# A change to a kernel

A Trainium2 kernel in Tile. Each change is traced through the code before it is run; then its result is given, and at the end why.

## The inputs

From the reference program:

~~~python
D_MODEL = 1024
BATCH = 1
SEQ = 1024
DEPTH = 2
N_MIXERS = 2
N_GLA = (DEPTH + 1) // 2
N_DIFF = DEPTH // 2
GLA_HEADS = 4
GLA_DK = D_MODEL // 2
GLA_DV = D_MODEL
GLA_HK = GLA_DK // GLA_HEADS
GLA_HV = GLA_DV // GLA_HEADS
GLA_GATE_RANK = 16
GLA_TAU = 16.0
GLA_CHUNK = 64
DIFF_HEADS = 8
DIFF_HEAD_DIM = D_MODEL // (2 * DIFF_HEADS)
Q_BLOCK = 128
D_FF = -(-8 * D_MODEL // (3 * 256)) * 256
NORM_EPS = 1e-6
SUBLN_EPS = 1e-5
kernel_name = "hybrid_gla_diffattn_swiglu"
_drawn_inputs = setup_inputs
def setup_inputs(seed: int = 0) -> dict:
    key = jax.random.key(seed)
    ks = jax.random.split(key, 20)
    D = D_MODEL
    def w(k, shape, fan_in):
        return jax.random.normal(k, shape, jnp.float32) * fan_in ** -0.5
    def gain(k, shape):
        return 1.0 + 0.02 * jax.random.normal(k, shape, jnp.float32)
    gla_in_w = 2 * GLA_DK + 2 * GLA_DV
    return {
        "x": jax.random.normal(ks[0], (BATCH, SEQ, D), jnp.float32),
        "gla_w_in": w(ks[1], (N_GLA, D, gla_in_w), D),
        "gla_w_gate_a": w(ks[2], (N_GLA, D, GLA_GATE_RANK), D),
        "gla_w_gate_b": w(ks[3], (N_GLA, GLA_GATE_RANK, GLA_DK), GLA_GATE_RANK),
        "gla_b_gate": 0.1 * jax.random.normal(ks[4], (N_GLA, GLA_DK), jnp.float32),
        "gla_norm": gain(ks[5], (N_GLA, GLA_HV)),
        "gla_w_out": w(ks[6], (N_GLA, GLA_DV, D), GLA_DV),
        "diff_w_in": w(ks[7], (N_DIFF, D, 3 * D), D),
        "diff_lam_q1": 0.1 * jax.random.normal(ks[8], (N_DIFF, DIFF_HEAD_DIM), jnp.float32),
        "diff_lam_k1": 0.1 * jax.random.normal(ks[9], (N_DIFF, DIFF_HEAD_DIM), jnp.float32),
        "diff_lam_q2": 0.1 * jax.random.normal(ks[10], (N_DIFF, DIFF_HEAD_DIM), jnp.float32),
        "diff_lam_k2": 0.1 * jax.random.normal(ks[11], (N_DIFF, DIFF_HEAD_DIM), jnp.float32),
        "diff_norm": gain(ks[12], (N_DIFF, 2 * DIFF_HEAD_DIM)),
        "diff_w_out": w(ks[13], (N_DIFF, D, D), D),
        "norm_mixer": gain(ks[14], (DEPTH, D)),
        "norm_ffn": gain(ks[15], (DEPTH, D)),
        "ffn_w_in": w(ks[16], (DEPTH, D, 2 * D_FF), D),
        "ffn_w_out": w(ks[17], (DEPTH, D_FF, D), D_FF),
        "norm_final": gain(ks[18], (D,)),
    }
def setup_inputs(seed=0):
    import zlib
    import numpy as np
    out = dict(_drawn_inputs(seed))
    spreads = {}
    factors = {'gla_norm': 3.797,
     'diff_lam_k1': 8.0,
     'diff_lam_q2': 8.0,
     'diff_norm': 6.419,
     'norm_ffn': 2.761,
     'norm_final': 2.902}
    for name, (base, spread) in spreads.items():
        noise = np.random.default_rng([zlib.crc32(name.encode()), seed]).standard_normal(out[name].shape)
        drawn = base * np.exp(spread * noise) if base else spread * noise
        out[name] = __import__('jax').numpy.asarray(drawn.astype(out[name].dtype))
    for name, factor in factors.items():
        out[name] = (out[name] * factor).astype(out[name].dtype)
    return out
~~~

## The kernel

This version passes the check below. Parts that the changes do not touch are left out, as marked.

~~~python
import math
from contextlib import ExitStack
import concourse.bass as bass
import concourse.tile as tile
from concourse import mybir
from concourse._compat import with_exitstack
F32 = mybir.dt.float32
F32R = mybir.dt.float32r
BF16 = mybir.dt.bfloat16
U8 = mybir.dt.uint8
AF = mybir.ActivationFunctionType
ALU = mybir.AluOpType
AX = mybir.AxisListType
P = 128
S = 1024
D = 1024
KD = D // P
NH = 2
HT = S // NH
GH = 4
CPH = HT // P
DH = 8
DFT = 22
KS = 3
LEVELS = (64, 32, 16, 8, 4, 2, 1)
LAMBDA_INIT = 0.8 - 0.6 * math.exp(-0.3 * 1)
def merge(main, filler):
    if not main:
        return list(filler)
    out, done = [], 0
    n, k = len(main), len(filler)
    for i, f in enumerate(main):
        out.append(f)
        upto = (i + 1) * k // n
        out.extend(filler[done:upto])
        done = upto
    return out
def emit(steps):
    for f in steps:
        f()
@with_exitstack
def trunk_kernel(ctx: ExitStack, tc: tile.TileContext, xT, gin, gv, ga, gb, gout,
                 din, dv, dout, fin, fout, vecs, lamv, outT):
    nc = tc.nc
    mm = nc.tensor.matmul
    const = ctx.enter_context(tc.tile_pool(name="const", bufs=1))
    xpool = ctx.enter_context(tc.tile_pool(name="xpool", bufs=1))
    hpool = ctx.enter_context(tc.tile_pool(name="hpool", bufs=1))
    tmp = ctx.enter_context(tc.tile_pool(name="tmp", bufs=2))
    ident = const.tile([P, P], F32, name="ident")
    identb = const.tile([P, P], BF16, name="identb")
    ones = const.tile([P, P], F32, name="ones")
    cmask = const.tile([P, P], BF16, name="cmask")
    vec = const.tile([P, 48], F32, name="vec")
    neglam = const.tile([P, 1], F32, name="neglam")
    gdiff = const.tile([P, 1], F32, name="gdiff")
    eps6 = const.tile([P, 1], F32, name="eps6")
    eps5 = const.tile([P, 1], F32, name="eps5")
    xt = [[xpool.tile([P, HT], F32, name=f"x{k}_{s}") for s in range(NH)] for k in range(KD)]
    for s in range(NH):
        for k in range(KD):
            nc.sync.dma_start(out=xt[k][s], in_=xT[k * P:(k + 1) * P, s * HT:(s + 1) * HT])
    nc.scalar.dma_start(out=vec, in_=vecs)
    nc.vector.memset(ones, 1.0)
    nc.vector.memset(eps6, 1e-6)
    nc.vector.memset(eps5, 1e-5)
    nc.gpsimd.affine_select(out=ident, in_=ones, pattern=[[-1, P]], base=0, channel_multiplier=1,
                            compare_op=ALU.is_equal, fill=0.0)
    nc.vector.tensor_copy(out=identb, in_=ident)
    nc.vector.memset(cmask, 0.0)
    nc.gpsimd.affine_select(out=cmask, in_=cmask, pattern=[[-1, P]], base=0, channel_multiplier=1,
                            compare_op=ALU.is_ge, fill=-1e30)
    dots = const.tile([P, 2], F32, name="dots")
    def lam_consts():
        lamb = tmp.tile([P, HT], F32, name="sq", bufs=2)[:, :256].rearrange("p (a b) -> p a b", a=4)
        nc.scalar.dma_start(out=lamb, in_=lamv.partition_broadcast(P))
        pr = tmp.tile([P, HT], F32, name="sq", bufs=2)[:, :128].rearrange("p (a b) -> p a b", a=2)
        for i in range(2):
            nc.vector.tensor_tensor(out=pr[:, i, :], in0=lamb[:, 2 * i, :], in1=lamb[:, 2 * i + 1, :], op=ALU.mult)
        nc.vector.reduce_sum(out=dots, in_=pr, axis=AX.X)
        nc.scalar.activation(out=dots, in_=dots, func=AF.Exp)
        nc.vector.tensor_tensor(out=neglam, in0=dots[:, 1:2], in1=dots[:, 0:1], op=ALU.subtract)
        nc.vector.tensor_scalar(out=neglam, in0=neglam, scalar1=-LAMBDA_INIT, scalar2=None, op0=ALU.add)
        nc.vector.tensor_scalar(out=gdiff, in0=vec[:, 42:43], scalar1=1.0 - LAMBDA_INIT, scalar2=None,
                                op0=ALU.mult)
    wp = {}
    def load_w(src):
        raw = wp["pool"].tile([P, 1024], F32, name="wraw", bufs=2)
        hi = wp["pool"].tile([P, 1024], F32R, name="whi")
        lo = wp["pool"].tile([P, 1024], F32R, name="wlo")
        nc.sync.dma_start(out=raw, in_=src)
        nc.scalar.copy(out=hi, in_=raw)
        tmp_last["w"] = nc.vector.tensor_tensor(out=lo, in0=raw, in1=hi.bitcast(F32), op=ALU.subtract).ins
        return hi, lo
    def split(hi, lo, src):
        ins = nc.scalar.copy(out=hi, in_=src)
        nc.vector.tensor_tensor(out=lo, in0=src, in1=hi.bitcast(F32), op=ALU.subtract)
        return ins
    def mm3(ps, ahi, alo, bhi, blo, start, stop):
        mm(ps, ahi, bhi, start=start, stop=False)
        mm(ps, ahi, blo, start=False, stop=False)
        mm(ps, alo, bhi, start=False, stop=stop)
    gemm_ps = {}
    tmp_last = {}
    def exp_ln_table():
        return tc.keep_in_program_order(nc.scalar.preload_act_table_set("natural_log_exp_and_others"))
    def scratch(name):
        return tmp.tile([P, HT], F32, name=name, bufs=2 if name == "sq" else 1)
    def rstd_of(sqsum, n, eps, pspool, tag, rs=None, t=None):
        ps = pspool.tile([P, HT], F32, name="ps_n", tag=tag)
        mm(ps, ones, sqsum, start=True, stop=True)
        rs = rs or scratch("rs")
        t = t or scratch("sq")
        nc.scalar.activation(out=rs, in_=ps, func=AF.Ln, scale=1.0 / n, bias=eps6 if eps == 1e-6 else eps5)
        tmp_last["rs"] = nc.scalar.activation(out=rs, in_=rs, func=AF.Exp, scale=-0.5).ins
        nc.vector.scalar_tensor_tensor(out=t, in0=ps, scalar=n * eps, in1=rs, op0=ALU.add, op1=ALU.mult)
        nc.vector.scalar_tensor_tensor(out=t, in0=t, scalar=-0.5 / n, in1=rs, op0=ALU.mult, op1=ALU.mult)
        nc.vector.scalar_tensor_tensor(out=rs, in0=t, scalar=1.5, in1=rs, op0=ALU.add, op1=ALU.mult)
        return rs
    def rms_stats(s, rs=None):
        acc = tmp.tile([P, HT], F32, name="sqacc", bufs=1)
        for k in range(KD):
            if k == 0:
                nc.scalar.activation(out=acc, in_=xt[k][s], func=AF.Square)
            else:
                sq = tmp.tile([P, HT], F32, name="sq", bufs=2)
                nc.scalar.activation(out=sq, in_=xt[k][s], func=AF.Square)
                tmp_last["sq"] = nc.vector.tensor_tensor(out=acc, in0=acc, in1=sq, op=ALU.add).ins
        return rstd_of(acc, D, 1e-6, gemm_ps["pool"], "psA", rs)
    hh = [[None] * NH for _ in range(KD)]
    hl = [[None] * NH for _ in range(KD)]
    def norm_h(gcol, s):
        rs = rms_stats(s)
        for k in range(KD):
            t = tmp.tile([P, HT], F32, name="sq", bufs=2)
            nc.vector.scalar_tensor_tensor(out=t, in0=xt[k][s], scalar=vec[:, gcol + k:gcol + k + 1],
                                           in1=rs, op0=ALU.mult, op1=ALU.mult)
            hh[k][s] = hpool.tile([P, HT], F32R, name=f"hh{k}_{s}")
            hl[k][s] = hpool.tile([P, HT], F32R, name=f"hl{k}_{s}")
            split(hh[k][s], hl[k][s], t)
    def h_of(s):
        return [hh[k][s] for k in range(KD)], [hl[k][s] for k in range(KD)]
    def proj_half(w, s, ps):
        hi, lo = w
        for k in range(KD):
            mm3(ps, hi[:, k * P:(k + 1) * P], lo[:, k * P:(k + 1) * P], hh[k][s], hl[k][s],
                k == 0, k == KD - 1)
    def proj_group(items, s):
        for k in range(KD):
            for (hi, lo), ps in items:
                mm3(ps, hi[:, k * P:(k + 1) * P], lo[:, k * P:(k + 1) * P], hh[k][s], hl[k][s],
                    k == 0, k == KD - 1)
    def out_half(wts, acts, s, m, pool=None):
        pool = pool or gemm_ps["pool"]
        ps = pool.tile([P, HT], F32, name="psA")
        n = len(wts)
        for i, ((hi, lo), (ah, al)) in enumerate(zip(wts, acts)):
            mm3(ps, hi[:, m * P:(m + 1) * P], lo[:, m * P:(m + 1) * P], ah, al, i == 0, i == n - 1)
        nc.vector.tensor_tensor(out=xt[m][s], in0=xt[m][s], in1=ps, op=ALU.add)
    with ExitStack() as pc:
        gp = pc.enter_context(tc.tile_pool(name="gp", bufs=1))
        wp["pool"] = pc.enter_context(tc.tile_pool(name="wpool0", bufs=4))
        psB = pc.enter_context(tc.tile_pool(name="psB", bufs=5, space=bass.MemoryType.PSUM))
        psA = pc.enter_context(tc.tile_pool(name="psA", bufs=3, space=bass.MemoryType.PSUM))
        gemm_ps["pool"] = psA
        with tc.issue_after(nc.scalar.preload_act_table_set("natural_log_exp_and_others").ins):
            norm_h(0, 0)
        spare = {"s": None, "i": 0}
        def work():
            if spare["s"] is None:
                return gp.tile([P, HT], F32, name="u", bufs=5)
            i = spare["i"] = (spare["i"] + 1) % 22
            if i >= 16:
                return gp.tile([P, HT], F32, name="u", bufs=5)
            return hpool.tile([P, HT], F32, name="u", tag=f"h{'hl'[i % 2]}{i // 2}_{spare['s']}")
        gbt = gp.tile([P, 512], F32, name="gbt")
        nc.scalar.dma_start(out=gbt, in_=gb)
        attn = [gp.tile([P, HT], F32, name=f"attn{i}") for i in range(2)]
        g1 = [gp.tile([P, HT], F32, name=f"g1_{s}") for s in range(NH)]
        umat = gp.tile([P, P], F32, name="umat")
        masks = {}
        tl = {}
        def gate1(s):
            w = load_w(ga)
            ps = psA.tile([P, HT], F32, name="psA")
            proj_half(w, s, ps)
            nc.vector.tensor_copy(out=g1[s], in_=ps)
            nc.vector.memset(g1[s][32:33, :], 1.0)
        def build_masks():
# ... lines 190 to 194 left out
            for m in LEVELS + (0,):
# ... lines 196 to 198 left out
                mk = gp.tile([P, n], U8, name=f"mask{m}")
# ... lines 200 to 210 left out
        def qk_out(which, u, ps):
            t = gp.tile([P, HT], F32, name=which, bufs=2)
            if which == "q":
                nc.scalar.mul(t, ps, 128 ** -0.5)
            else:
                nc.scalar.copy(out=t, in_=ps)
            tl[which, u] = t
        def norm_late():
            with tc.issue_after(tl["done", GH - 2].ins):
                norm_h(0, 1)
        def qkv_steps(u):
            s, h = divmod(u, GH)
            steps = []
            def qk(which, idx):
                w = load_w(gin[idx])
                ps = psA.tile([P, HT], F32, name="psA")
                proj_half(w, s, ps)
                qk_out(which, u, ps)
            def vstep(t, c):
                if t == 0:
                    c["w"] = [load_w(gv[h, i]) for i in range(2)]
                if t % 2 == 0:
                    c["ps"] = psA.tile([P, HT], F32, name="psA")
                    tl["v", u, t // 2] = gp.tile([P, 2, 256], F32, name=f"v{t // 2}", bufs=2)
                ps = c["ps"][:, (t % 2) * 256:(t % 2 + 1) * 256]
                o = t * P
                for k in range(KD):
                    hi, lo = c["w"][k // 4]
                    j = (k % 4) * 256
                    mm3(ps, hh[k][s][:, o:o + P], hl[k][s][:, o:o + P], hi[:, j:j + 256], lo[:, j:j + 256],
                        k == 0, k == KD - 1)
                if t % 2 == 1:
# ... lines 243 to 252 left out
        def r_steps(u):
            s, h = divmod(u, GH)
            def rstep(vt):
                w = load_w(gin[8 + 2 * h + vt])
                ps = psA.tile([P, HT], F32, name="psA")
                proj_half(w, s, ps)
                t = gp.tile([P, HT], F32, name=f"sr{vt}")
                nc.scalar.copy(out=t, in_=ps)
                tl["r", u, vt] = t
            return [lambda vt=vt: rstep(vt) for vt in range(2)]
        def unit_steps(u):
            s, h = divmod(u, GH)
            c = {}
            steps = []
            at = attn[u % 2]
            def gate():
                zp = psB.tile([P, HT], F32, name="psB")
# ... lines 270 to 278 left out
                bp = psB.tile([P, HT], F32, name="psB")
                for t in range(CPH):
                    mm(bp[:, t * P:(t + 1) * P], gk[:, t * P:(t + 1) * P], umat, start=True, stop=True)
                tl["b", u] = gp.tile([P, HT], F32, name="b", bufs=2)
                nc.scalar.copy(out=tl["b", u], in_=bp)
            tl["gate", u] = gate
            def level(m):
# ... lines 286 to 290 left out
                L = work()
                Lv = v4(L)
                ps = psB.tile([P, HT], F32, name="psB")
# ... lines 294 to 309 left out
            def diag():
                q, k = tl["q", u], tl["k", u]
                ps = psB.tile([P, HT], F32, name="psB")
                for t in range(CPH):
                    sl = slice(t * P, (t + 1) * P)
                    mm(ps[:, sl], k[:, sl], q[:, sl], start=True, stop=True)
                nc.vector.copy_predicated(out=at, mask=masks[0], data=ps)
            def kdec():
# ... lines 318 to 325 left out
                tp = psB.tile([P, HT], F32, name="psB")
# ... lines 327 to 330 left out
            def qdec():
                eb = work()
                nc.scalar.activation(out=eb, in_=tl["b", u], func=AF.Exp)
                c["last"] = gp.tile([P, CPH], F32, name="last", bufs=2)
                nc.vector.tensor_copy(out=c["last"], in_=eb.rearrange("p (c t) -> p c t", t=P)[:, :, P - 1])
                nc.vector.tensor_tensor(out=eb, in0=eb, in1=tl["q", u], op=ALU.mult)
                c["qe"] = eb
            def state():
                kdT, last = c["kdT"], c["last"]
                for t in range(c["n"]):
                    if t % 2 == 0:
                        kv = psB.tile([P, HT], F32, name="psB")
# ... lines 343 to 345 left out
                    if t == CPH - 1:
                        st = gp.tile([P, 256], F32, name=f"sth{h}")
                    else:
                        st = gp.tile([P, 256], F32, name="st", bufs=3)
# ... lines 350 to 355 left out
            def outp(vt):
                ps = psB.tile([P, HT], F32, name="psB")
                vs = slice(vt * P, (vt + 1) * P)
                for t in range(CPH):
                    cc = s * CPH + t
                    sl = slice(t * P, (t + 1) * P)
                    mm(ps[:, sl], tl["v", u, t // 2][:, t % 2, vs], at[:, sl], start=True, stop=cc == 0)
                    if cc > 0:
                        mm(ps[:, sl], tl["s", h, cc][:, vs], c["qe"][:, sl], start=False, stop=True)
                o = work()
                nc.scalar.copy(out=o, in_=ps)
                c["o", vt] = o
            def norm():
                for vt in range(2):
                    nc.scalar.activation(out=tl["r", u, vt], in_=tl["r", u, vt], func=AF.Silu)
                with tc.issue_after(exp_ln_table().ins):
                    norm2()
            def norm2():
                acc = tmp.tile([P, HT], F32, name="sqacc", bufs=1)
                sq = tmp.tile([P, HT], F32, name="sq", bufs=2)
# ... lines 376 to 379 left out
                for vt in range(2):
# ... lines 381 to 384 left out
                    oh = gp.tile([P, HT], F32R, name=f"oh{vt}", bufs=1)
                    ol = gp.tile([P, HT], F32R, name=f"ol{vt}", bufs=1)
                    tl["done", u] = split(oh, ol, o)
                    tl["on", u, vt] = (oh, ol)
            steps.append(lambda: level(64))
# ... lines 390 to 401 left out
        def out_steps(u):
            s, h = divmod(u, GH)
            c = {}
            def one(m):
                if m == 0:
                    c["w"] = [load_w(gout[(2 * h + i) * P:(2 * h + i + 1) * P, :]) for i in range(2)]
                out_half(c["w"], [tl["on", u, vt] for vt in range(2)], s, m)
            return [lambda m=m: one(m) for m in range(KD)]
        w0 = [load_w(ga), load_w(gin[0]), load_w(gin[4])]
        pss = [psA.tile([P, HT], F32, name="psA") for _ in range(3)]
        proj_group(list(zip(w0, pss)), 0)
# ... lines 413 to 419 left out
        NU = NH * GH
# ... lines 421 to 441 left out
    def swiglu(layer, gcol, next_norm, first=0, post=None):
        a, b = first, 1 - first
        JS = range(KS)
        KP = range(2 * KS, KD)
        with ExitStack() as pc:
            fp = pc.enter_context(tc.tile_pool(name=f"fp{layer}", bufs=1, reuse_waits="tile"))
            psP = pc.enter_context(tc.tile_pool(name=f"psP{layer}", bufs=6, space=bass.MemoryType.PSUM,
                                                reuse_waits="tile"))
            psF = pc.enter_context(tc.tile_pool(name=f"psF{layer}", bufs=2, space=bass.MemoryType.PSUM,
                                                reuse_waits="tile"))
            gemm_ps["pool"] = psF
            acts, W, st = {}, {}, {}
            W1 = 2 * KS * P
            def bank():
                return psP.tile([P, HT], F32, name="psP")
            def ftile(name, shape=HT, dt=F32, bufs=1):
                return fp.tile([P, shape], dt, name=name, bufs=bufs)
            def blocks(hi, lo, n, o=0):
                return [(hi[:, o + j * P:o + (j + 1) * P], lo[:, o + j * P:o + (j + 1) * P]) for j in range(n)]
            def load_raw(i):
                raw = ftile("wraw", 1024, bufs=2)
                nc.sync.dma_start(out=raw, in_=fin[layer, i])
                return raw
            def gate_blocks(raw):
                hi, lo = ftile("gh", W1, F32R), ftile("gl", W1, F32R)
                split(hi, lo, raw[:, :W1])
                g = blocks(hi, lo, 2 * KS)
                if W1 < 1024:
                    hi, lo = ftile("gph", 1024 - W1, F32R), ftile("gpl", 1024 - W1, F32R)
                    split(hi, lo, raw[:, W1:])
                    g += blocks(hi, lo, KD - 2 * KS)
                return g
            def up_blocks(raw):
                n = KS * P
                hi, lo = ftile("uh", 1024 - n, F32R), ftile("ul", 1024 - n, F32R)
                split(hi, lo, raw[:, n:])
                return blocks(hi, lo, KD - KS)
            def prep_gate(f, early=False):
                w = W[f] = {}
                raw = w["raw_g"] = load_raw(f)
                if early:
                    g = []
                    for i in range(2):
                        hi, lo = ftile("woh", dt=F32R, bufs=2), ftile("wol", dt=F32R, bufs=2)
                        split(hi, lo, raw[:, i * 512:(i + 1) * 512])
                        g += blocks(hi, lo, 4)
                else:
                    g = gate_blocks(raw)
                w["A11"], w["A12"], w["Ag"] = g[:KS], g[KS:2 * KS], g[2 * KS:]
            def prep_direct(f):
                w = W[f] = {}
                w["g"] = gate_blocks(load_raw(f))
                raw = load_raw(DFT + f)
                u = up_blocks(raw)
                hi, lo = ftile("s12h", W1, F32R)[:, :KS * P], ftile("s12l", W1, F32R)[:, :KS * P]
                split(hi, lo, raw[:, :KS * P])
                w["u"] = blocks(hi, lo, KS) + u
            def direct(f, s, ks, hs):
                pg, pu = bank(), bank()
                n = len(ks)
                for i, k in enumerate(ks):
                    for ps, w in ((pg, W[f]["g"]), (pu, W[f]["u"])):
                        mm3(ps, *w[k], *hs[k], i == 0, i == n - 1)
                return pg, pu
            def direct_out(f, s, pg, pu):
                sg = ftile("sg")
                nc.scalar.activation(out=sg, in_=pg, func=AF.Silu)
                finish(f, s, sg, pu)
            def prep_up(f):
# ... lines 511 to 520 left out
                s12h, s12l = ftile("s12h", 2 * n, F32R), ftile("s12l", 2 * n, F32R)
                split(s12h, s12l, ru[:, :2 * n])
                tt(out=rg[:, n:2 * n], in0=rg[:, n:2 * n], in1=ru[:, n:2 * n], op=ALU.subtract)
                s34h, s34l = ftile("s34h", 2 * n, F32R), ftile("s34l", 2 * n, F32R)
                split(s34h, s34l, rg[:, :2 * n])
                w["S1"], w["S2"] = blocks(s12h, s12l, KS), blocks(s12h, s12l, KS, n)
                w["S3"], w["S4"] = blocks(s34h, s34l, KS), blocks(s34h, s34l, KS, n)
            def prod(ps, terms, cont=False):
                n = len(terms)
                for i, ((ah, al), (bh, bl)) in enumerate(terms):
                    s = i == 0 and not cont
                    mm(ps, ah, bh, start=s, stop=False, skip_group_check=cont)
                    mm(ps, ah, bl, start=False, stop=False, skip_group_check=cont)
                    mm(ps, al, bh, start=False, stop=i == n - 1, skip_group_check=cont)
            B = {}
            def plain(s):
                return [(hh[k][s], hl[k][s]) for k in KP]
            def pairs(f, wn, bn):
                return list(zip(W[f][wn], B[bn]))
            tt = nc.vector.tensor_tensor
            def t_p1(early):
                return ftile("ah", bufs=4) if early else tmp.tile([P, HT], F32, name="rs", bufs=1)
            def first_part(f, early=False):
                d = st[f] = {}
                d["A"] = bank()
                prod(d["A"], pairs(f, "A11", "B11"))
                d["p1"] = t_p1(early)
                nc.scalar.copy(out=d["p1"], in_=d["A"])
            def p2(f):
                d = st[f]
                prod(d["A"], pairs(f, "A12", "B21") + list(zip(W[f]["Ag"], plain(a))), cont=True)
                d["sg"] = ftile("sg")
                nc.scalar.activation(out=d["sg"], in_=d["A"], func=AF.Silu)
            def p6(f):
                d = st[f]
                d["B"] = bank()
                prod(d["B"], pairs(f, "S2", "T2"))
                d["u2"] = tmp.tile([P, HT], F32, name="sq", bufs=2)
                tt(out=d["u2"], in0=d["p1"], in1=d["B"], op=ALU.add)
            def p5(f):
                d = st[f]
                d["C"] = bank()
                prod(d["C"], pairs(f, "S1", "T1"))
                d["p5"] = tmp.tile([P, HT], F32, name="sqacc", bufs=1)
                nc.scalar.copy(out=d["p5"], in_=d["C"])
            def plain_up_b(f):
                d = st[f]
                if len(KP):
                    d["H"] = bank()
                    prod(d["H"], list(zip(W[f]["Au"], plain(b))))
            def p7(f):
                d = st[f]
                prod(d["B"], pairs(f, "S3", "T3"), cont=True)
                d["u3"] = tmp.tile([P, HT], F32, name="sq", bufs=2)
                tt(out=d["u3"], in0=d["p1"], in1=d["B"], op=ALU.add)
                tt(out=d["p1"], in0=d["u3"], in1=d["D"], op=ALU.add)
                finish(f, a, d["p1"], d["sg"])
            def plain_up_a(f):
                d = st[f]
                d["D"] = bank()
                if len(KP):
                    prod(d["D"], list(zip(W[f]["Au"], plain(a))))
            def p3(f):
                prod(st[f]["C"], pairs(f, "S4", "B22") + list(zip(W[f]["Ag"], plain(b))), cont=True)
            def p3_out(f):
                d = st[f]
                tt(out=d["u2"], in0=d["u2"], in1=d["C"], op=ALU.add)
                tmp_last["silu"] = nc.scalar.activation(out=d["u2"], in_=d["u2"], func=AF.Silu).ins
                if "H" in d:
                    tt(out=d["p5"], in0=d["p5"], in1=d["H"], op=ALU.add)
            def p4(f):
                prod(st[f]["D"], pairs(f, "A22", "T4"), cont=len(KP) > 0)
            def last(f):
                d = st[f]
                tt(out=d["u3"], in0=d["u3"], in1=d["p5"], op=ALU.add)
                finish(f, b, d["u3"], d["u2"])
            def finish(f, s, up, gate):
                tt(out=up, in0=up, in1=gate, op=ALU.mult)
                ah, al = act_tiles(f, s)
                split(ah, al, up)
                acts[f, s] = (ah, al)
            def act_tiles(f, s):
                if f >= DFT - 2 and s == b:
                    i = f - (DFT - 2)
                    return [hpool.tile([P, HT], F32R, name=f"h{c}{i}_{b}") for c in "hl"]
                return ftile("ah", dt=F32R, bufs=4), ftile("al", dt=F32R, bufs=4)
            def load_out(f, mh, tiles=None):
                raw = ftile("woraw", bufs=2)
                nc.sync.dma_start(out=raw, in_=fout[layer, f * P:(f + 1) * P, mh * HT:(mh + 1) * HT])
                if tiles is None:
                    tiles = ftile("woh", dt=F32R, bufs=2), ftile("wol", dt=F32R, bufs=2)
                split(*tiles, raw)
                return tiles
            def outp(w, fs, s, mh):
                for i in range(4):
                    m = 4 * mh + i
                    ps = psF.tile([P, HT], F32, name="psA")
                    for j, (hi, lo) in enumerate(w):
                        mm3(ps, hi[:, i * P:(i + 1) * P], lo[:, i * P:(i + 1) * P], *acts[fs[j], s],
                            j == 0, j == len(w) - 1)
                    tt(out=xt[m][s], in0=xt[m][s], in1=ps, op=ALU.add)
            def out_chunk(fs, ss, mh):
                w = [load_out(f, mh) for f in fs]
                for s in ss:
                    outp(w, fs, s, mh)
            def tail_weights():
                slots = [(4, j) for j in JS] + [(2, j) for j in JS] + [(3, j) for j in JS]
                w = [[], []]
                for f in range(DFT - 4, DFT):
                    raw = ftile("wraw", 1024, bufs=2)
                    nc.sync.dma_start(out=raw, in_=fout[layer, f * P:(f + 1) * P, :])
                    for mh in range(2):
                        t = t_tiles(*slots.pop(0))
                        split(*t, raw[:, mh * HT:(mh + 1) * HT])
                        w[mh].append(t)
                return w
            def t_tiles(n, j):
                if n == 1:
                    return [hpool.tile([P, HT], F32R, name=f"h{c}{j}_{b}") for c in "hl"]
                return [ftile(f"t{n}{c}{j}", dt=F32R) for c in "hl"]
            def whole(t, k):
                tt(out=t, in0=hh[k][a].bitcast(F32), in1=hl[k][a].bitcast(F32), op=ALU.add)
                return t
            def normed(k, rs, t):
                nc.vector.scalar_tensor_tensor(out=t, in0=xt[k][b], scalar=vec[:, gcol + k:gcol + k + 1],
                                               in1=rs, op0=ALU.mult, op1=ALU.mult)
                return t
            def keep(k, t):
                hh[k][b] = hpool.tile([P, HT], F32R, name=f"hh{k}_{b}")
                hl[k][b] = hpool.tile([P, HT], F32R, name=f"hl{k}_{b}")
                split(hh[k][b], hl[k][b], t)
            def norm_b():
                rs = c["rs"]
                with tc.issue_after(tmp_last["sq"]):
                    c["d11"] = [whole(ftile(f"t4h{j}"), j) for j in JS]
                    c["d21"] = [whole(ftile(f"t3l{j}"), KS + j) for j in JS]
                h = {}
                for k in KP:
                    keep(k, normed(k, rs, tmp.tile([P, HT], F32, name="sq", bufs=2)))
                    h[k] = hh[k][b], hl[k][b]
                s34 = [ftile(f"s34{x}", W1)[:, :HT] for x in "hl"]
                c["t22"] = [s34[j] if j < 2 else ftile("al", bufs=4) for j in JS]
                for j in JS:
                    keep(KS + j, normed(KS + j, rs, c["t22"][j]))
                    h[KS + j] = hh[KS + j][b], hl[KS + j][b]
                c["t12"] = [ftile("ah" if j == KS - 1 else "al", bufs=4) for j in JS]
                for j in JS:
                    h[j] = ftile(f"t3h{j}", dt=F32R), ftile(f"t4l{j}", dt=F32R)
                    split(*h[j], normed(j, rs, c["t12"][j]))
                B["B22"] = [h[KS + j] for j in JS]
                return h
            def combos():
                c["t2"] = c["t22"]
                t1, t2, t3, t4 = c["d11"], c["t22"], c["t12"], c["d21"]
                for j in JS:
                    tt(out=t1[j], in0=t3[j], in1=t1[j], op=ALU.subtract)
                    nc.gpsimd.tensor_tensor(out=t3[j], in0=t2[j], in1=t3[j], op=ALU.subtract)
                    t2n = c["t2"][j]
                    tt(out=t2n, in0=t2[j], in1=t1[j], op=ALU.subtract)
                    nc.gpsimd.tensor_tensor(out=t4[j], in0=t4[j], in1=t2n, op=ALU.subtract)
                for n, t in ((2, c["t2"]), (1, t1), (4, t4), (3, t3)):
                    B[f"T{n}"] = [t_tiles(n, j) for j in JS]
                    for j in JS:
                        split(*B[f"T{n}"][j], t[j])
            c = {}
            c["rs"] = rms_stats(b, hpool.tile([P, HT], F32, name=f"hl{KS - 1}_{b}"))
            B["B11"] = [(hh[j][a], hl[j][a]) for j in JS]
            B["B21"] = [(hh[KS + j][a], hl[KS + j][a]) for j in JS]
            prep_direct(0)
            ha = direct(0, a, range(KD), [(hh[k][a], hl[k][a]) for k in range(KD)])
            prep_gate(1, True)
            h = norm_b()
            with tc.issue_after(tmp_last["rs"]):
                first_part(1, True)
                direct_out(0, a, *ha)
                p2(1)
            prep_up(1)
            direct_out(0, b, *direct(0, b, list(KP) + list(range(KS, 2 * KS)) + list(JS), h))
            combos()
            def part1(f):
                if f > 1:
                    prep_gate(f)
                    prep_up(f)
                    first_part(f)
                plain_up_a(f)
                p4(f)
            def part2(f):
                plain_up_b(f)
                p6(f)
                if f > 1:
                    p2(f)
            def part3(f):
                p5(f)
                p7(f)
                p3(f)
                p3_out(f)
                last(f)
            NC = DFT // 2
            part1(1)
            part2(1)
            part3(1)
            for i in range(1, NC):
                f = 2 * i
                ss = (a, b) if i < NC - 1 else (a,)
                part1(f)
                out_chunk((f - 2, f - 1), ss, 0)
                part2(f)
                out_chunk((f - 2, f - 1), ss, 1)
                part3(f)
                part1(f + 1)
                part2(f + 1)
                part3(f + 1)
            w = tail_weights()
            for mh in range(2):
                outp(w[mh][2:], (DFT - 2, DFT - 1), a, mh)
            with tc.issue_after(tmp_last["silu"]):
                pre = exp_ln_table()
            with tc.issue_after(pre.ins):
                next_norm()
            for mh in range(2):
                outp(w[mh], tuple(range(DFT - 4, DFT)), b, mh)
            if post is not None:
                post()
    swiglu(0, 16, lambda: norm_h(8, 0))
    with ExitStack() as pc:
        wp["pool"] = pc.enter_context(tc.tile_pool(name="wpool1", bufs=4, reuse_waits="tile"))
        ap = pc.enter_context(tc.tile_pool(name="ap", bufs=1, reuse_waits="tile"))
        psS = pc.enter_context(tc.tile_pool(name="psS", bufs=2, space=bass.MemoryType.PSUM, reuse_waits="tile"))
        psC = pc.enter_context(tc.tile_pool(name="psC", bufs=1, space=bass.MemoryType.PSUM, reuse_waits="tile"))
        psA = pc.enter_context(tc.tile_pool(name="psD", bufs=2, space=bass.MemoryType.PSUM, reuse_waits="tile"))
        gemm_ps["pool"] = psA
        ql = [[ap.tile([P, HT], F32R, name=f"ql{i}_{m}") for m in range(2)] for i in range(2)]
        for i in range(2):
            for m in range(2):
                nc.gpsimd.memset(ql[i][m][64:128, :].bitcast(F32), 0.0)
        tl = {}
        scale = 64 ** -0.5
        def dproj_steps(n):
            cq, ck, cv = {}, {}, {}
            def qstep(s):
                if "w" not in cq:
                    cq["w"] = load_w(din[n])
                ps = psA.tile([P, HT], F32, name="psA")
                proj_half(cq["w"], s, ps)
                for m in range(2):
                    src = ps[64 * m:64 * m + 64, :]
                    hi = ap.tile([P, HT], F32R, name=f"qh{m}", bufs=2)
                    nc.scalar.copy(out=hi[0:64, :], in_=src)
                    nc.scalar.copy(out=hi[64:128, :], in_=src)
                    nc.vector.tensor_tensor(out=ql[s][m][0:64, :], in0=src, in1=hi[0:64, :].bitcast(F32),
                                            op=ALU.subtract)
                    tl["q", n, s, m] = (hi, ql[s][m])
            def kstep(s):
                if "w" not in ck:
                    ck["w"] = load_w(din[DH + n])
                ps = psA.tile([P, HT], F32, name="psA")
                proj_half(ck["w"], s, ps)
                for m in range(2):
                    src = ps[64 * m:64 * m + 64, :]
                    kk = ap.tile([P, HT], F32R, name=f"kk{m}", bufs=3)
                    nc.scalar.copy(out=kk[0:64, :], in_=src)
                    nc.vector.tensor_tensor(out=kk[64:128, :], in0=src, in1=kk[0:64, :].bitcast(F32),
                                            op=ALU.subtract)
                    tl["k", n, s, m] = kk
            def vstep(t):
                if t == 0:
                    cv["w"] = [load_w(dv[n // 2, i]) for i in range(2)]
                    tl["v", n // 2] = ap.tile([P, 8, 256], F32, name="vd", bufs=1)
                if t % 2 == 0:
                    cv["ps"] = psA.tile([P, HT], F32, name="psA")
                ps = cv["ps"][:, (t % 2) * 256:(t % 2 + 1) * 256]
                s, o = t // CPH, (t % CPH) * P
                for k in range(KD):
                    hi, lo = cv["w"][k // 4]
                    j = (k % 4) * 256
                    mm3(ps, hh[k][s][:, o:o + P], hl[k][s][:, o:o + P], hi[:, j:j + 256], lo[:, j:j + 256],
                        k == 0, k == KD - 1)
                if t % 2 == 1:
                    nc.scalar.copy(out=tl["v", n // 2][:, t - 1:t + 1, :].rearrange("p a b -> p (a b)"),
                                   in_=cv["ps"])
            Q = [lambda s=s: qstep(s) for s in range(NH)]
            K = [lambda s=s: kstep(s) for s in range(NH)]
            V = [lambda t=t: vstep(t) for t in range(8)] if n % 2 == 0 else []
            return Q, K, V
        def att_steps(n, s):
            v = n % 2
            c = {}
            def scores(i):
                W = (i + 1) * P
                o = (i % CPH) * P
                sums = []
                for m in range(2):
                    qh, qlo = tl["q", n, s, m]
                    sp = psS.tile([P, S], F32, name="sp")
                    for b in range((W + HT - 1) // HT):
                        w = min(HT, W - b * HT)
                        kk = tl["k", n, b, m]
                        out = sp[:, b * HT:b * HT + w]
                        lastb = b * HT + w == W
                        mm(out, qh[:, o:o + P], kk[:, :w], start=True, stop=False)
                        mm(out, qlo[:, o:o + P], kk[:, :w], start=False, stop=not lastb)
                        if lastb:
                            mm(sp[:, W - P:W], identb, cmask, start=False, stop=True)
                    mx = ap.tile([P, 1], F32, name="mx", bufs=4)
                    nc.vector.reduce_max(out=mx, in_=sp[:, :W], axis=AX.X)
                    nc.vector.tensor_scalar(out=mx, in0=mx, scalar1=-scale, scalar2=None, op0=ALU.mult)
                    p = ap.tile([P, S], F32, name=f"p{m}", bufs=2 - m)
                    sm = ap.tile([P, 1], F32, name="sm", bufs=6)
                    nc.scalar.activation(out=p[:, :W], in_=sp[:, :W], func=AF.Exp, scale=scale, bias=mx,
                                         accum_out=sm)
                    nc.vector.reciprocal(out=sm, in_=sm)
                    if m == 1:
                        nc.vector.tensor_tensor(out=sm, in0=sm, in1=neglam, op=ALU.mult)
                    c["p", i, m] = p
                    sums.append(sm)
                p0, p1 = c["p", i, 0], c["p", i, 1]
                nc.vector.tensor_scalar(out=p0[:, :W], in0=p0[:, :W], scalar1=sums[0], scalar2=None, op0=ALU.mult)
                nc.vector.scalar_tensor_tensor(out=p0[:, :W], in0=p1[:, :W], scalar=sums[1], in1=p0[:, :W],
                                               op0=ALU.mult, op1=ALU.add)
            def values(i):
                o = (i % CPH) * P
                p0 = c["p", i, 0]
                aT = ap.tile([P, S], F32, name="aT", bufs=1)
                for b0 in range(0, i + 1, 4):
                    nb = min(4, i + 1 - b0)
                    tp = psC.tile([P, HT], F32, name="psC")
                    for j in range(nb):
                        nc.tensor.transpose(tp[:, j * P:(j + 1) * P], p0[:, (b0 + j) * P:(b0 + j + 1) * P], ident)
                    nc.scalar.copy(out=aT[:, b0 * P:(b0 + nb) * P], in_=tp[:, :nb * P])
                if o == 0:
                    c["op"] = psC.tile([P, HT], F32, name="psO")
                for j in range(i + 1):
                    mm(c["op"][:, o:o + P], tl["v", n // 2][:, j, v * P:(v + 1) * P], aT[:, j * P:(j + 1) * P],
                       start=j == 0, stop=j == i)
            def dnorm():
                if (n, s) == (DH - 1, 0):
                    o, sq, rs, t = [hpool.tile([P, HT], F32, name=f"h{x}_0") for x in ("h0", "l0", "h1", "l1")]
                else:
                    o, sq, rs, t = scratch("sqacc"), scratch("sq"), None, None
                nc.scalar.copy(out=o, in_=c["op"])
                nc.scalar.activation(out=sq, in_=o, func=AF.Square)
                rs = rstd_of(sq, 128, 1e-5, psC, "psC", rs, t)
                nc.vector.scalar_tensor_tensor(out=o, in0=o, scalar=gdiff, in1=rs, op0=ALU.mult, op1=ALU.mult)
                oh = ap.tile([P, HT], F32R, name="doh", bufs=2)
                ol = ap.tile([P, HT], F32R, name="dol", bufs=2)
                split(oh, ol, o)
                tl["on", n, s] = (oh, ol)
            i0 = s * CPH
            st = [lambda: scores(i0)]
            for i in range(i0, i0 + CPH):
                if i + 1 < i0 + CPH:
                    st.append(lambda i=i: scores(i + 1))
                st.append(lambda i=i: values(i))
            st.append(dnorm)
            return st
        def dout_steps(n, s):
            c = wout.setdefault(n, {})
            def one(m):
                if "w" not in c:
                    c["w"] = [load_w(dout[n * P:(n + 1) * P, :])]
                out_half(c["w"], [tl["on", n, s]], s, m)
            return [lambda m=m: one(m) for m in range(KD)]
        wout = {}
        proj = [dproj_steps(n) for n in range(DH)]
        Q, K, V = proj[0]
        emit([Q[0], K[0]])
        with tc.issue_after(tmp_last["w"]):
            norm_h(8, 1)
        emit(V[:4])
        for n in range(DH - 1):
            Q, K, V = proj[n]
            dprev = dout_steps(n - 1, 1) if n > 0 else []
            if n > 0 and V:
                emit([Q[1], K[1]] + V[:4])
                emit(merge(att_steps(n, 0), merge(dprev, V[4:])))
            else:
                emit(merge(att_steps(n, 0), [Q[1], K[1]] + merge(dprev, V[4:])))
            Q, K, V = proj[n + 1]
            emit(merge(att_steps(n, 1), [Q[0], K[0]] + dout_steps(n, 0)))
        n = DH - 1
        emit([K[1], Q[1]])
        emit(merge(att_steps(n, 1), dout_steps(n - 1, 1)))
        emit(merge(att_steps(n, 0), dout_steps(n, 1)))
        norm_h(24, 1)
        emit(dout_steps(n, 0))
    def final(s):
        rs = rms_stats(s)
        for k in range(KD):
            nc.vector.scalar_tensor_tensor(out=xt[k][s], in0=xt[k][s], scalar=vec[:, 32 + k:33 + k], in1=rs,
                                           op0=ALU.mult, op1=ALU.mult)
            nc.sync.dma_start(out=outT[k * P:(k + 1) * P, s * HT:(s + 1) * HT], in_=xt[k][s])
    swiglu(1, 24, lambda: final(1), first=1, post=lambda: final(0))
def _layout(i):
    import numpy as np
    f = lambda a: np.ascontiguousarray(np.asarray(a))
    def mtiles(w):
        k, m = w.shape
        return f(w.reshape(k // P, P, m // P, P).transpose(2, 1, 0, 3).reshape(m // P, P, (k // P) * P))
    def vtiles(w):
        k, m = w.shape
        return f(w.reshape(2, 4, P, m // 256, 256).transpose(3, 0, 2, 1, 4).reshape(m // 256, 2, P, 1024))
    a = {n: np.asarray(v) for n, v in i.items()}
    gw, dw = a["gla_w_in"][0], a["diff_w_in"][0]
    out = {}
    out["xT"] = f(a["x"][0].T)
    out["gin"] = mtiles(np.concatenate([gw[:, :1024], gw[:, 2048:]], axis=1))
    out["gv"] = vtiles(gw[:, 1024:2048])
    out["ga"] = mtiles(np.pad(a["gla_w_gate_a"][0], ((0, 0), (0, 112))))[0]
    gb = np.zeros((P, 512), np.float32)
    gb[:16] = a["gla_w_gate_b"][0]
    gb[32] = a["gla_b_gate"][0]
    out["gb"] = gb
    out["gout"] = f(a["gla_w_out"][0])
    out["din"] = mtiles(dw[:, :2048])
    out["dv"] = vtiles(dw[:, 2048:])
    out["dout"] = f(a["diff_w_out"][0])
    out["fin"] = f(np.stack([mtiles(a["ffn_w_in"][l]) for l in range(2)]))
    out["fout"] = f(a["ffn_w_out"])
    col = lambda v: v.reshape(-1, P).T
    vecs = np.zeros((P, 48), np.float32)
    for j, v in enumerate((a["norm_mixer"][0], a["norm_mixer"][1], a["norm_ffn"][0], a["norm_ffn"][1],
                           a["norm_final"])):
        vecs[:, 8 * j:8 * j + 8] = col(v)
    vecs[:, 40:42] = col(a["gla_norm"][0])
    vecs[:, 42:43] = col(a["diff_norm"][0])
    out["vecs"] = vecs
    out["lamv"] = f(np.stack([a[n][0] for n in ("diff_lam_q1", "diff_lam_k1", "diff_lam_q2", "diff_lam_k2")]))
    return out
_ORDER = ["xT", "gin", "gv", "ga", "gb", "gout", "din", "dv", "dout", "fin", "fout", "vecs", "lamv"]
def kernel(**inputs):
    import numpy as np
    import concourse.bacc as _bacc
    import concourse.tile as _tile
    from concourse import mybir as _mybir
    from concourse.bass_utils import run_bass_kernel_spmd as _run
    nc = _bacc.Bacc("TRN2", target_bir_lowering=False, num_devices=1)
    lay = _layout(inputs)
    arrays, args = {}, []
    for name in _ORDER:
        a = lay[name]
        arrays[f"in_{name}"] = a
        args.append(nc.dram_tensor(f"in_{name}", a.shape, _mybir.dt.from_np(a.dtype), kind="ExternalInput").ap())
    args.append(nc.dram_tensor("out_0", (D, S), _mybir.dt.float32, kind="ExternalOutput").ap())
    with _tile.TileContext(nc) as tc:
        trunk_kernel(tc, *args)
    r = _run(nc, [arrays], core_ids=[0])
    return np.ascontiguousarray(r.results[0]["out_0"].T)[None]
~~~

## The check

Each version is built for the chip and then run in the instruction-level simulator with its race detector on. The run must end, and the outputs must be finite and agree with the reference within bounds. A version can fail by a data race, a semaphore race, a deadlock, NaN or inf, wrong values, a read of memory that it has not written, or a refusal by the build. The simulator fills memory that was never written with NaN and refuses most reads of bytes that still belong to an earlier tile. Tile gives a tile its slot at its first write; tiles of one tag take their slots in the order in which the code first writes them, while other ready work may be reordered; a deadlock over slots is found when the kernel is built.

## Change 1, to the kernel above

~~~diff
--- before.py
+++ after.py
@@ -84,10 +84,10 @@
         nc.vector.tensor_scalar(out=gdiff, in0=vec[:, 42:43], scalar1=1.0 - LAMBDA_INIT, scalar2=None,
                                 op0=ALU.mult)
     wp = {}
-    def load_w(src):
+    def load_w(src, kind="w", bufs=None):
         raw = wp["pool"].tile([P, 1024], F32, name="wraw", bufs=2)
-        hi = wp["pool"].tile([P, 1024], F32R, name="whi")
-        lo = wp["pool"].tile([P, 1024], F32R, name="wlo")
+        hi = wp["pool"].tile([P, 1024], F32R, name=f"{kind}hi", bufs=bufs)
+        lo = wp["pool"].tile([P, 1024], F32R, name=f"{kind}lo", bufs=bufs)
         nc.sync.dma_start(out=raw, in_=src)
         nc.scalar.copy(out=hi, in_=raw)
         tmp_last["w"] = nc.vector.tensor_tensor(out=lo, in0=raw, in1=hi.bitcast(F32), op=ALU.subtract).ins
@@ -743,7 +743,7 @@
                 post()
     swiglu(0, 16, lambda: norm_h(8, 0))
     with ExitStack() as pc:
-        wp["pool"] = pc.enter_context(tc.tile_pool(name="wpool1", bufs=4, reuse_waits="tile"))
+        wp["pool"] = pc.enter_context(tc.tile_pool(name="wpool1", bufs=3, reuse_waits="tile"))
         ap = pc.enter_context(tc.tile_pool(name="ap", bufs=1, reuse_waits="tile"))
         psS = pc.enter_context(tc.tile_pool(name="psS", bufs=2, space=bass.MemoryType.PSUM, reuse_waits="tile"))
         psC = pc.enter_context(tc.tile_pool(name="psC", bufs=1, space=bass.MemoryType.PSUM, reuse_waits="tile"))
@@ -877,7 +877,7 @@
             c = wout.setdefault(n, {})
             def one(m):
                 if "w" not in c:
-                    c["w"] = [load_w(dout[n * P:(n + 1) * P, :])]
+                    c["w"] = [load_w(dout[n * P:(n + 1) * P, :], "wo", 1)]
                 out_half(c["w"], [tl["on", n, s]], s, m)
             return [lambda m=m: one(m) for m in range(KD)]
         wout = {}
~~~

### Trace

1. The diff, in order.
 - Hunk 1: `load_w` gains `kind` and `bufs`. The split halves now take tags `whi`/`wlo` by default, or `{kind}hi`/`{kind}lo`. `wraw` keeps bufs=2.
 - Hunk 2: pool `wpool1` goes from `bufs=4` to `bufs=3`, so `whi` and `wlo` have 3 slots each in the attention phase.
 - Hunk 3: the `dout` weights move to tags `wohi`/`wolo` with 1 slot each.

2. Names and space. With `kind="w"` the tags are spelled as before, and `wpool0` callers pass no `bufs`, so the first phase keeps 4 slots. In `wpool1` a `[P, 1024]` 4-byte tile is 4096 B per partition. Before, whi + wlo took 2 × 4 × 4096 = 32768 B; now 2 × 3 × 4096 + 2 × 1 × 4096 = 32768 B. Space is unchanged. The `wohi`/`wolo` tiles are written by the same ScalarE copy and VectorE subtract, and those operands stay SBUF.

3. Is one `wo` slot enough? `wout.setdefault(n, {})` shares one load between `dout_steps(n, 0)` and `dout_steps(n, 1)`.
 - n=0: the load comes with `att_steps(0, 1)`, the last reads come as `dprev` beside `att_steps(1, 0)`. The wo load for n=1 comes later, with `att_steps(1, 1)`.
 - n=3 behaves the same way: `dprev` for n=3 is emitted in trip 4 before `dout_steps(4, 0)`.
 - End: `dout_steps(6, 1)` runs with `att_steps(7, 1)`, then `dout_steps(7, 1)` loads wo for 7, and `dout_steps(7, 0)` reuses it.
 Each load follows the previous tile's last reader in the code, so the single slot only delays a load.

4. Are three `whi` slots enough at the start? First trip by hand.
 - `emit([Q[0], K[0]])`: `cq["w"] = load_w(din[n])` takes slot 0, `ck["w"] = load_w(din[DH + n])` takes slot 1. Both are kept, because `qstep(1)` and `kstep(1)` read them again.
 - `norm_h(8, 1)` takes no weight tile.
 - `emit(V[:4])`: `vstep(0)` runs `cv["w"] = [load_w(dv[n // 2, i]) for i in range(2)]`. The first takes slot 2. The second is a fourth live tile.
 The fourth therefore needs a release from one of three tiles: wq0 (last read in Q[1]), wk0 (last read in K[1]), or the first V weight (last read in V[7]).

5. Where are Q[1] and K[1] for n=0? The test `if n > 0 and V` is false, so they come from `merge(att_steps(n, 0), [Q[1], K[1]] + ...)`, after V[:4] in the code. Can the scheduler hoist Q[1] past the blocked V work? Its weight and `hh[k][1]` can be ready, so the PSUM tile decides. `psA` here is the pool named psD, `bufs=2`, tag `psA`. In code order its tiles are: Q[0], K[0], the statistic tile of `norm_h`, V[0]/V[1], V[2]/V[3], then Q[1]. The first three can be released.

6. The tag is first written in code order, so V01 and V23 come before Q[1]. V01 can start with k=0..3 from the first V weight, but k=4..7 read `cv["w"][1]`. Its copy `nc.scalar.copy(out=tl["v", n // 2]...)` depends on those products, so V01 holds its slot. V23 stalls at k=4 likewise, or never starts. Q[1]'s tile cannot get a slot before V01 or V23 is released.

7. The cycle closes: second V weight → release of wq0, wk0 or the first V weight; wq0 → Q[1] → psA slot → V01 or V23 released → second V weight. K[1]'s tile comes after Q[1]'s and is blocked too; V[7] needs the second V weight directly. With 4 slots the second V weight had its own place, and the first `dout` load came after Q[1].

8. Later even trips: n=2 emits `[Q[1], K[1]] + V[:4]`, so wq2 and wk2 can be released before the V pair. The fault belongs to the first trip. Odd trips load only wq and wk, at most two new tiles. The left-out lines lie in the first phase and swiglu and do not touch this cycle.

9. Weighing: the `wo` slot and space close without fault; the four live weights over three slots close a cycle on every order that keeps the first writes of a tag in code order. The forecast is a deadlock over slots, met when the kernel is built.

Verdict before the run: it deadlocks (chance of passing: 4 in 100).

### Result

The version deadlocked.

~~~text
DeadlockException: Deadlock detected!
Tile whi_9840 (needed by I-9843, InstTensorCopy from kernel.py::92) is waiting for a slot of tag 'whi' (without tag= or offset=, a tile's tag is its name) of pool 'wpool1' (bufs=3); all of that tag's slots are held by whi_9678, whi_9717, whi_9834.
Tile wraw_10358 (needed by I-10361, InstDMACopy from kernel.py::91) is waiting for a slot of tag 'wraw' (without tag= or offset=, a tile's tag is its name) of pool 'wpool1' (bufs=2); all of that tag's slots are held by wraw_10290, wraw_9839.
Tile psA_9996 (needed by I-9997, InstMatmult from kernel.py::100) is waiting for a slot of tag 'psA' (without tag= or offset=, a tile's tag is its name) of pool 'psD' (bufs=2); all of that tag's slots are held by psA_9846, psA_9896.
Tile aT_10091 (needed by I-10095, InstTensorCopy from kernel.py::849) is waiting for a slot of tag 'aT' (without tag= or offset=, a tile's tag is its name) of pool 'ap' (bufs=1); all of that tag's slots are held by aT_10029.
Tile psC_10174 (needed by I-10175, InstMatmult from kernel.py::848) is waiting for a slot of tag 'psC' (without tag= or offset=, a tile's tag is its name) of pool 'psC' (bufs=1); all of that tag's slots are held by psC_10092.
If the tiles on a line above must be live at the same time, raise bufs= for their tag or give some of them another tag.
  line 964, in kernel: with _tile.TileContext(nc) as tc:
~~~

## Trying a fix

Step 7 found it: `whi_9840` is the second V weight; `whi_9678`, `whi_9717` and `whi_9834` are wq0, wk0 and the first V weight; `psA_9996` is Q[1]'s tile, behind `psA_9846` and `psA_9896`. The repair must put Q[1] and K[1] before V, as trip 2 does.

~~~diff
--- before.py
+++ after.py
@@ -887,9 +887,8 @@
         with tc.issue_after(tmp_last["w"]):
             norm_h(8, 1)
-        emit(V[:4])
         for n in range(DH - 1):
             Q, K, V = proj[n]
             dprev = dout_steps(n - 1, 1) if n > 0 else []
-            if n > 0 and V:
+            if V:
                 emit([Q[1], K[1]] + V[:4])
                 emit(merge(att_steps(n, 0), merge(dprev, V[4:])))
~~~

Trip 0 now emits Q[1], K[1], then V[:4], so wq0 and wk0 have their last readers before the second V weight asks for one of three slots. The two `qh` and three `kk` slots per m hold what trip 2 already holds. Space is unchanged, and `dprev` is empty in trip 0, which `merge` accepts. The remaining risk is a slot cycle through `wraw` or `psA`, but every needed release precedes its request in the code. Chance of passing: 92 in 100.

The patched version passed the check.

The pass confirms that the first trip no longer closes the slot cycle; the patched version was not run on a chip. It cures the fault and keeps the three `whi` slots and the `wo` tag. It gives up V[:4] beside `norm_h(8, 1)`, and Q[1] and K[1] spread among `att_steps(0, 0)`. "The repair must put Q[1] and K[1] before V" is too strong: Q[1] alone would release wq0.

## Why change 1 failed

The deciding rule is from the check: a tile gets its slot at its first write, and tiles of one tag are first written in code order. So the weight that Q[1] would release could not come free while the V tiles held the `psA` slots. Before the change, `bufs=4` on `wpool1` gave each of the four weights its own slot.

On a chip. The build stops while the instructions are being ordered, so no program exists and nothing reaches a chip.

The trace in hindsight. Steps 4 to 7 decided it, and they hold.

Step 8 is false as worded: "Odd trips load only wq and wk". Each trip of the loop also loads a `dout` weight through `dout_steps(n, 0)`, under `wo` in this version; the count of two holds for `whi` alone. The pass of the patched version bears out its remark that the fault belongs to the first trip.

Step 6 left open whether V[2]/V[3] "never starts"; both `psA` slots are held, and a tile gets its slot at its first write, so it did start. No deciding step rested on left-out lines.

To carry over. When a tag loses a slot, count its tiles live at the fullest point of every trip; the first or last trip may emit its work in another order than the rest. If they exceed the slots, follow whether the step that frees one needs the waiting tile itself, or a slot of any tag held by work that waits for that tile.
